# A change to a kernel

A Trainium2 kernel in raw Bass. Each change is traced through the code before it is run; then its result is given, and at the end why.

## The inputs

From the reference program:

~~~python
D_MODEL = 2048
BATCH = 1
SEQ = 256
DEPTH = 1
GRID_W = 64
CTX_LEN = 256
EPS = 1e-6
N_BRANCH = 3
N_MOD = 6
N_HEADS = 16
N_KV_HEADS = 4
HEAD_DIM = 128
GROUP = N_HEADS // N_KV_HEADS
ROPE_PAIRS = HEAD_DIM // 4
ROPE_THETA = 10000.0
Q_BLOCK = 128
Q_WIDTH = N_HEADS * HEAD_DIM
KV_WIDTH = N_KV_HEADS * HEAD_DIM
LRU_WIDTH = D_MODEL
LRU_BLOCKS = 16
LRU_BLOCK = LRU_WIDTH // LRU_BLOCKS
LRU_CONV = 4
LRU_C = 8.0
SC_WIDTH = D_MODEL
SC_CONV = 3
PEER_HEADS = 8
PEER_NKEYS = 128
PEER_EXPERTS = PEER_NKEYS * PEER_NKEYS
PEER_QDIM = 256
PEER_TOPK = 16
PEER_BLOCK = 64
IN_SPLITS = (Q_WIDTH, KV_WIDTH, KV_WIDTH, LRU_WIDTH, LRU_WIDTH, SC_WIDTH, SC_WIDTH, SC_WIDTH, N_BRANCH * D_MODEL)
IN_WIDTH = Q_WIDTH + 2 * KV_WIDTH + 2 * LRU_WIDTH + 3 * SC_WIDTH + N_BRANCH * D_MODEL
kernel_name = 'hybrid_dit_gqa_rglru_shortconv_peer'
~~~

The reference program's inputs, by name, type and shape:

~~~text
x: float32 [1, 256, 2048]
c: float32 [1, 2048]
ctx: float32 [1, 256, 2048]
c_ctx: float32 [2048]
w_mod: float32 [1, 2048, 12288]
b_mod: float32 [1, 12288]
norm_mix: float32 [1, 2048]
norm_ffn: float32 [1, 2048]
w_in: float32 [1, 2048, 19456]
q_norm: float32 [1, 128]
k_norm: float32 [1, 128]
lru_conv_w: float32 [1, 4, 2048]
lru_conv_b: float32 [1, 2048]
lru_wa: float32 [1, 2, 16, 128, 128]
lru_ba: float32 [1, 2, 2048]
lru_wx: float32 [1, 2, 16, 128, 128]
lru_bx: float32 [1, 2, 2048]
lru_lambda: float32 [1, 2, 2048]
sc_conv_w: float32 [1, 3, 2048]
sc_conv_b: float32 [1, 2048]
w_o_attn: float32 [1, 2048, 2048]
w_o_lru: float32 [1, 2048, 2048]
w_o_sc: float32 [1, 2048, 2048]
w_out: float32 [1, 2048, 2048]
peer_wq: float32 [1, 2048, 2048]
peer_k1: float32 [1, 8, 128, 128]
peer_k2: float32 [1, 8, 128, 128]
peer_u: float32 [1, 16384, 2048]
peer_v: float32 [1, 16384, 2048]
~~~

## The kernel

This version passes the check below. Parts that the changes do not touch are left out, as marked.

~~~python
import itertools
import numpy as np
import concourse.bass as bass
from concourse import mybir
from contextlib import ExitStack
F32 = mybir.dt.float32
F32R = mybir.dt.float32r
U32 = mybir.dt.uint32
ALU = mybir.AluOpType
ACT = mybir.ActivationFunctionType
AX = mybir.AxisListType
P = 128
D = 2048
KT = D // P
# ... lines 15 to 27 left out
RING = 4
# ... lines 29 to 53 left out
PW = _at
# ... lines 55 to 64 left out
    def __init__(self, sem, names, primed=False):
        self.sem, self.names, self.ahead, self.next = sem, list(names), len(names) if primed else 0, 0
# ... lines 67 to 74 left out
def build(nc, a_stream, a_params, a_consts, a_x, a_ctx, a_gates, a_gains, a_crow, a_wmod, a_bmod, a_gffn, a_keys, a_u, a_v, out):
    ctx = ExitStack()
    with ctx:
        m_dram = nc.dram_tensor("m_rows", [4, D], F32, kind="Internal").ap()
        m_flat = m_dram.rearrange("r (c n) -> (r c) n", n=P)
        def sem(name):
            return ctx.enter_context(nc.semaphore(name))
# ... lines 82 to 88 left out
        W = [sb(f"w{s}", s * HB, [P, HK, CW]) for s in range(RING)]
        R_SPLIT = RING * HB
# ... lines 91 to 105 left out
        R_C = 204800
        par = sb("par", R_C, [P, PW])
# ... lines 108 to 114 left out
        def pc(name, i=0, n=1):
            return par[:, PCOLS[name][0] + i:PCOLS[name][0] + i + n]
# ... lines 117 to 152 left out
        mcols = sb("mcols", R_D + 2240, [P, MT])
        mcb = sb("mcb", R_D + 2496, [P, MT])
        gcol = sb("gcol", R_D + 2752, [P, KT])
        fsq = sb("fsq", R_D + 2816, [P, 2, NW])
        kT = sb("kT", R_E, [P, KVH, 2 * T])
        vT = sb("vT", R_E + 8192, [P, 4, KVH * HD])
        o = R_BR
        kA = sb("kA", o, [P, 4, KVH * HD]); o += 8192
        kQ = sb("kQ", o, [P, 4, KVH * HD]); o += 8192
        kP = sb("kP", o, [P, 2, KVH * HD]); o += 4096
        cosk = sb("cosk", o, [P, 2, HD]); o += 1024
        sink = sb("sink", o, [P, 2, HD]); o += 1024
        gain = sb("gain", o, [P, 2, HD]); o += 1024
        kss = sb("kss", o, [P, 4 * KVH]); o += 64
        kri = sb("kri", o, [P, 4 * KVH]); o += 64
        o = R_HC
        qA = sb("qA", o, [P, 2, 4 * HD]); o += 4096
        qB = sb("qB", o, [P, 2, 4 * HD]); o += 4096
        pr = sb("pr", o, [P, 3, 2 * T]); o += 6144
        pT = sb("pT", o, [P, 2, 4, T]); o += 8192
        qT_ = sb("qT_", o, [P, 2, 4, T]); o += 8192
        peak = sb("peak", o, [P, 4]); o += 32
        bias_ = sb("bias", o, [P, 4]); o += 32
        psum_ = sb("psum", o, [P, 4]); o += 32
        pinv = sb("pinv", o, [P, 4]); o += 32
        qss = sb("qss", o, [P, 8]); o += 32
        qri = sb("qri", o, [P, 2, 8]); o += 64
        assert o <= R_HC + 32768
        cg = sb("cg", R_HC, [P, 2 * T])
        cu = sb("cu", R_HC + 2048, [P, 2, T + SC_TAPS - 1])
        cv = sb("cv", R_HC + 4128, [P, 2, T])
        cb = sb("cb", R_HC + 6176, [P, 2 * T])
        yf = pair("y", R_HC)
        x2 = sb("x2", R_HX, [P, 2, D])
        xm = sb("xm", R_E, [P, WIDE])
        hN = [sb(f"hN{t}", at, [P, D]) for t, at in enumerate((R_Y, R_HC + 24576))]
        hS = [sb(f"hS{t}", at, [P, D]) for t, at in enumerate((R_HX + 16384, R_HC + 16384))]
        hT = sb("hT", R_HC, [P, KT, T])
        NU, NV = 4, 8
        U = [sb(f"u{i}", R_HX + 16384 + 8192 * i, [P, D]) for i in range(NU)]
        WX = [sb(f"wx{s}", R_SPLIT + s * HB, [P, HK, CW]) for s in range(4)]
        V = [sb(f"v{i}", at, [P, D]) for i, at in enumerate(
            [R_Y + 16384, R_Y + 8192, 2 * HB, 3 * HB] + [R_SPLIT + 8192 * i for i in range(4)])]
        acc = sb("acc", R_HX + 16384 + 8192 * NU, [P, 2, D])
        WA = [sb(f"wa{s}", R_HX + 16384 + 8192 * NU + s * HB, [P, HK, CW]) for s in range(2)]
        m2r = sb("m2r", R_E + 16384, [P, D])
        m3r = sb("m3r", R_Y + 8192, [P, D])
        m4r = sb("m4r", R_BR, [P, D])
        gfr = sb("gfr", R_BR + 8192, [P, D])
        m5r = sb("m5r", R_HC + 16384, [P, D])
        o = R_Y + 24576
        keys = sb("keys", o, [P, 2, NKEYS]); o += 1024
        qT = sb("qT", o, [P, 3, 2, T]); o += 6144
        rep = sb("rep", o, [P, 2 * NKEYS]); o += 1024
        cand = sb("cand", o, [P, TOPK, TOPK]); o += 1024
        crep = sb("crep", o, [P, TOPK, TOPK]); o += 1024
        oh = sb("oh", o, [P, TOPK, TOPK]); o += 1024
        dg = sb("dg", o, [P, 4, P]); o += 2048
        tv = sb("tv", o, [P, 2, TOPK]); o += 128
        ti = sb("ti", o, [P, 2, TOPK], U32); o += 128
        tif = sb("tif", o, [P, 2, TOPK]); o += 128
        ts_ = sb("ts_", o, [P, TOPK]); o += 64
        tp = sb("tp", o, [P, TOPK], U32); o += 64
        tph = sb("tph", o, [P, 2, TOPK], U32); o += 128
        tpf = sb("tpf", o, [P, 2, TOPK]); o += 128
        te = sb("te", o, [P, 2, TOPK]); o += 128
        tn = sb("tn", o, [P, 8]); o += 32
        assert o <= R_E + 16384 + 3 * WIDE * 4
        o = R_D + 2848
        idx = sb("idx", o, [P, 2, 2, TOPK], U32); o += 256
        gate = sb("gate", o, [P, 2, TOPK]); o += 128
        dot = sb("dot", o, [P, 2, TOPK]); o += 128
        gw = sb("gw", o, [P, TOPK]); o += 64
        gs = sb("gs", o, [P, TOPK]); o += 64
        wt = sb("wt", o, [P, 2, TOPK]); o += 128
        assert o <= ARENA, o
        fst = sb("fst", R_D + 1184, [P, 8])
        junk2 = sb("junk2", R_E + 2048, [P, WIDE])
        ps = ctx.enter_context(nc.psum_tensor("ps", [P, 8, 2 * T], F32))
        arrived = [sem(f"arrived{s}") for s in range(RING)]
# ... lines 233 to 239 stand in the diff
        crow_in, brow_in, m_stored = sem("crow_in"), sem("brow_in"), sem("m_stored")
        rows_in = sem("rows_in")
        keys_in, stored = sem("keys_in"), sem("stored")
        wx_in = [sem(f"wx_in{s}") for s in range(4)]
        wa_in = [sem(f"wa_in{s}") for s in range(2)]
        u_in = [sem(f"u_in{i}") for i in range(NU)]
        v_in = [sem(f"v_in{i}") for i in range(NV)]
        A0 = Steps(sem("act_start"), ["sig", "ez"] + [f"ss{i}" for i in range(4)] + ["rt", "xn0", "xn1"])
        V0_ = Steps(sem("dve_start"), ["ones", "tiny", "eps", "st", "sh", "sl", "neg", "abs", "z2", "rz", "s", "s2", "q0"]
                    + [f"q{i}" for i in range(1, 8)] + ["s1", "mx", "sp", "c4", "c8", "rin"] + ["xn2", "xn3"])
        P0 = Steps(sem("pe_start"), [f"xT{k}" for k in range(KT)])
        MODS, MP = MOD_H // 4, 4
        FREED = (3, 4, 7, 8)
        mod_hi, mod_lo = sem("mod_hi"), sem("mod_lo")
        xt_copied = [sem("xt_dve"), sem("xt_act")]
        rows_copied, rows_turned = sem("rows_copied"), sem("rows_turned")
        VM = Steps(sem("dve_mod"), ["b0", "b1", "s0", "s1"])
        AH = Steps(sem("act_h"), ["vc", "hc", "hx"])
        VV = Steps(sem("dve_v"), ["x"])
        VH = Steps(sem("dve_h"), [f"lo_{w}" for w in "cx"])
        SIDES = (("c", hc, 0, 1), ("x", hx, T, 0))
        PL = Steps(sem("pe_lru"), [f"g{b}{d}{w}" for b in (0, 1) for d in (0, 1) for w in "ri"], primed=True)
        AD = Steps(sem("act_pad"), ["pad0", "pad1"], primed=True)
        AL = Steps(sem("act_lru"), ["gq"] + [w for b in (0, 1) for w in
                   [f"{w}{b}" for w in ("r0_", "i0_", "r1_", "i1_", "t0_", "t1_", "e0_", "e1_", "sq", "rc")] + ([] if b else ["gs"])], primed=True)
        VT = Steps(sem("dve_taps"), [f"tap{b}{k}" for b in (0, 1) for k in range(4)], primed=True)
        VL = Steps(sem("dve_lru"), [w for b in (0, 1) for w in [f"iu{b}"] + ([] if b else ["gp", "gx"])
                   + [f"{w}{b}" for w in ("n1", "n2", "a", "dq", "dr", "sf", "sc", "sx", "hs")] + ([] if b else ["gl"])
                   + [f"{w}{b}" for w in ("ly", "bh", "bl")]], primed=True)
        VZ = Steps(sem("dve_pad"), ["lru", "sc"])
        AO = [Steps(sem(f"act_out{b}"), ["sg"], primed=True) for b in range(3)]
        VO = [Steps(sem(f"dve_out{b}"), ["z"] + ["ya"] * (b > 0), primed=True) for b in range(3)]
        PY = Steps(sem("pe_y"), ["t"])
        AY = Steps(sem("act_y"), ["h0", "h1"])
        YL = Steps(sem("dve_y"), ["l0", "l1"])
        AC = Steps(sem("act_silu"), ["sig"])
        VY = Steps(sem("dve_silu"), ["s"])
        PT = Steps(sem("pe_mrows"), ["t"])
        VB = Steps(sem("dve_mrows"), ["b", "c", "g"])
        gains_in = sem("gains_in")
        k_squared, k_rooted, k_turned, k_stored, v_stored = (sem(f"k_{w}") for w in ("squared", "rooted", "turned", "stored", "values"))
        VK = Steps(sem("dve_keys"), ["ck", "sk0", "sk1", "cq", "sq0", "sq1", "ss", "rc", "n0", "g0", "n1", "g1"]
                   + [f"{w}{i}" for i in (2, 3) for w in ("n", "c", "s0", "s1", "a")])
        q_squared, q_rooted, q_turned, q_stored = (sem(f"q_{w}") for w in ("squared", "rooted", "turned", "stored"))
        VN = Steps(sem("dve_rope"), ["c0", "c1", "ss", "s00", "s01", "a0", "s10", "s11", "a1", "rc", "sc"])
        scored, p_turned, heads_done = sem("scored"), sem("p_turned"), sem("heads_done")
        exps_done, p_stored = sem("exps_done"), sem("p_stored")
        VQ = Steps(sem("dve_peaks"), ["mx", "nm"])
        VP = Steps(sem("dve_norms"), ["rs", "pn"])
        VH_ = Steps(sem("dve_heads"), ["hi", "lo"])
        AS = Steps(sem("act_sc"), ["cg0", "cg1"], primed=True)
        VS = Steps(sem("dve_sc"), [w for i in (0, 1) for w in [f"cu{i}"] + [f"k{k}{b}_{i}" for k in range(SC_TAPS) for b in (0, 1)] + [f"{w}{i}" for w in ("bg", "bh", "bl")]], primed=True)
        VW = Steps(sem("dve_wout"), [f"{w}{c}{t}" for c in (0, 1) for t in (0, 1) for w in ("m", "a")], primed=True)
        VF = Steps(sem("dve_ffn"), ["g1"] + [w for t in (0, 1) for w in (f"ss{t}", f"rc{t}", f"x{t}1", f"hm{t}", f"ha{t}")] + ["acc0"])
        first_half = sem("first_half")
        m5_masked, m5_spread, m5_in = sem("m5_masked"), sem("m5_spread"), sem("m5_in")
        AF = Steps(sem("act_ffn"), [f"sq{c}{t}" for c in range(NW - 1) for t in (0, 1)] + ["pre"]
                   + [w for t in (0, 1) for w in [f"sq{NW - 1}{t}", f"rt{t}", f"x{t}0"] + [f"h{k}_{t}" for k in range(KT)]])
        PF = Steps(sem("pe_ffn"), [f"t{k}_{t}" for t in (0, 1) for k in range(KT)])
        PQ = Steps(sem("pe_first"), ["a0", "b0", "b1"])
        VQ0 = Steps(sem("dve_first"), ["r0", "q0"])
        AQ0 = Steps(sem("act_first"), ["r1"])
        VI = Steps(sem("dve_indices"), ["ma0", "ia0", "mr0", "ma1", "ia1", "mr1", "cand", "ma2", "ia2", "mr2", "fi", "hi", "lo", "fp", "o1", "p1", "e1", "o2", "p2", "e2", "idx"])
        PR = Steps(sem("pe_route"), ["s0", "s1"])
        AR = Steps(sem("act_queries"), ["q"])
        AX_ = Steps(sem("act_gates"), ["ex0", "ex1"])
        top = [f"{w}{s}" for s in (0, 1) for w in ("ma", "ia", "mr", "mb", "ib")]
        VR = Steps(sem("dve_route"), [w + f"_{t}" for t in (0, 1) for w in top + ["cand", "ma2", "ia2", "mr2", "mb2", "ib2",
                   "fi", "nm", "hi", "lo", "fp", "o1", "p1", "e1", "o2", "p2", "e2", "idx", "rg", "gt"]])
        AG = Steps(sem("act_gelu"), ["sg0", "sg1"])
        AE = Steps(sem("act_experts"), [f"dg{t}{k}" for t in (0, 1) for k in range(TOPK)], primed=True)
        VE = Steps(sem("dve_experts"), [w for t in (0, 1) for w in [f"d{t}{k}" for k in range(TOPK)]
                   + [f"{w}{t}" for w in ("g1", "g2", "g3", "g4", "w")]], primed=True)
        VA = Steps(sem("dve_adds"), ["ac0", "ac1"], primed=True)
        PE_ = Steps(sem("pe_experts"), [f"v{t}{k}" for t in (0, 1) for k in range(TOPK)], primed=True)
        VX = Steps(sem("dve_last"), ["m", "o", "m1", "p1"] + [f"{w}{b}" for b in range(4) for w in "xo"])
        ON_DVE = (1, 3, 5, 7, 9, 11, 13)
        ON_PE = tuple(k for k in range(TOPK) if k not in ON_DVE)
        last_pe, last_dve, last_bank, last_dg = sem("last_pe"), sem("last_dve"), sem("last_bank"), sem("last_dg")
        def query_bank(h):
            return h if h < 4 else (4, 7)[h % 2]
        def last_used(k):
            return (last_dve, ON_DVE.index(k) + 1) if k in ON_DVE else (last_pe, ON_PE.index(k) + 1)
        PRIMED_V = [VT, VL] + VO + [VS, VW, VE, VA]
        PRIMED_A = [AD, AL] + AO + [AS, AE]
        PRIMED_P = [PL, PE_]
        block = ctx.enter_context(nc.Block())
        def apart(engine):
# ... lines 328 to 334 stand in the diff
                    .then_inc(arrived[s], 16)
            def by_pe(i0, i1):
                with sp.Fori(i0, i1) as i:
                    for s in range(RING):
                        sp.wait_ge(piece_used, i * (2 * RING) + 2 * (s - RING + 1))
                        load(i, s)
            for i in range(1, LRU0 // RING + 1):
                for s in (2, 0, 3, 1):
                    if s < 2:
                        sp.wait_ge(mod_lo, MP * (i - 1) + 2 * (s + 1))
                    else:
                        sp.wait_ge(piece_used, 8 * (i - 1) + 4 * s - 6)
                    sp.dma_start(W[s][:, :, :], a_stream[i * RING + s].rearrange("p (k n) -> p k n", n=CW)).then_inc(arrived[s], 16)
            with sp.Fori(LRU0 // RING + 1, WQ0 // RING + 1) as i:
                for s in range(RING):
                    sp.wait_ge(lo_done, i * (2 * RING) + 2 * (s - RING + 1 - LRU0))
                    load(i, s)
            sp.wait_ge(piece_used, 2 * WQ0 - 3)
            for s in range(4):
                sp.dma_start(WX[s][:, :, :], a_stream[WQ0 + 4 + s].rearrange("p (k n) -> p k n", n=CW)).then_inc(wx_in[s], 16)
            for h, of in ((4, 0), (6, 4), (7, 6)):
                for s in (0, 1):
                    sp.wait_ge(piece_used, 2 * (WQ0 + 2 * of + s + 1))
                    sp.dma_start(W[s][:, :, :], a_stream[WQ0 + 2 * h + s].rearrange("p (k n) -> p k n", n=CW)).then_inc(arrived[s], 16)
            sp.wait_ge(*VX.at(0, "o"))
            sp.wait_ge(v_in[NV - 1], PH * (2 * TOPK // NV) * 16)
            sp.dma_start(out[0], acc[:, 0, :]).then_inc(stored, 16)
            for b in range(4):
                sp.wait_ge(*VX.at(0, f"o{b}"))
                sp.dma_start(out[1][:, b * WIDE:(b + 1) * WIDE], acc[:, 1, b * WIDE:(b + 1) * WIDE]).then_inc(stored, 16)
            sp.wait_ge(stored, 80)
        @block.tensor
        def _(pe):
            for st_ in PRIMED_P:
                pe.sem_inc(st_.sem, st_.ahead)
            mm = nc.tensor.matmul
            def pieces(first, turn, per, p0, n):
                for p in range(p0, p0 + n):
                    pe.wait_ge(lo_done, turn * per + 2 * (first - LRU0) + p + 1)
                    yield (p - p0) * PIECE, wh[p % SPLITS], wl[p % SPLITS]
            def proj(first, turn, p0, outs, moving, per=8, part=range(4)):
                for p in part:
                    (k0, hi, lo), = pieces(first, turn, per, p0 + p, 1)
                    for kk in range(PIECE):
                        k = p * PIECE + kk
                        started = set()
                        for blk in (0, 1):
                            cols = slice(blk * P, (blk + 1) * P)
                            for w, parts in ((hi, (0, 1)), (lo, (0,))):
                                for i, src in enumerate(moving):
                                    bank, c0 = outs(blk, i)
                                    for part_ in parts:
                                        last = mm(ps[:, bank, c0:c0 + T], w[:, kk, cols], src[part_][:, k, :],
                                                  start=(k == 0 and bank not in started), stop=(k == KT - 1), skip_group_check=True)
                                        started.add(bank)
                    last.then_inc(piece_used, 1)
            def proj_both(first, turn, p0, banks, per=8, part=range(4)):
                for p in part:
                    (k0, hi, lo), = pieces(first, turn, per, p0 + p, 1)
                    for kk in range(PIECE):
                        k = p * PIECE + kk
                        for blk in (0, 1):
                            cols = slice(blk * P, (blk + 1) * P)
                            for n, (w, part_) in enumerate(((hi, 0), (hi, 1), (lo, 0))):
                                last = mm(ps[:, banks + blk, :].rearrange("p (s t) -> p s t", s=2), w[:, kk, cols], both[:, :, part_, k, :],
                                          start=(k == 0 and n == 0), stop=(k == KT - 1 and n == 2), skip_group_check=True)
                    last.then_inc(piece_used, 1)
            def tokens(first, turn, per, p0, outs, still):
                for p in range(4):
                    (k0, hi, lo), = pieces(first, turn, per, p0 + p, 1)
                    for kk in range(PIECE):
                        k = p * PIECE + kk
                        for t, (src, tile) in enumerate(still):
                            out_, first_in_bank = outs(t)
                            cols = slice(tile * P, (tile + 1) * P)
                            mm(out_, src[0][:, k, cols], hi[:, kk, :], start=(k == 0 and first_in_bank), stop=False, skip_group_check=True)
                            mm(out_, src[0][:, k, cols], lo[:, kk, :], start=False, stop=False, skip_group_check=True)
                            last = mm(out_, src[1][:, k, cols], hi[:, kk, :], start=False, stop=(k == KT - 1), skip_group_check=True)
                    last.then_inc(piece_used, 1)
            def wide(first, turn, per, p0, bank, src, part=range(8), still=None, free=True):
# ... lines 415 to 462 left out
            pe.wait_ge(par_in, 32)
# ... lines 464 to 674 left out
            def first_queries(k, t):
                q, kk = divmod(k, HK)
                if kk == 0 and t == 0:
                    pe.wait_ge(arrived[q], 16 * (WQ0 // RING + 1))
# ... lines 679 to 714 left out
            first_scores(1)
            def route(h):
                for q in (0, 1):
                    if h == 1:
                        w, in_, n = W[2 + q], arrived[2 + q], 16 * (WQ0 // RING + 1)
                    elif h < 4:
                        w, in_, n = WX[2 * h + q - 4], wx_in[2 * h + q - 4], 16
                    elif h == 5:
                        w, in_, n = WA[q], wa_in[q], 16
                    else:
                        w, in_, n = W[q], arrived[q], 16 * (WQ0 // RING + {4: 2, 6: 3, 7: 4}[h])
                    pe.wait_ge(in_, n)
                    if h > 5 and q == 0:
                        pe.wait_ge(*AR.at(h - 2, "q"))
                    for kk in range(HK):
                        k = q * HK + kk
                        for blk in (0, 1):
                            last = mm(ps[:, query_bank(h), blk * T:(blk + 1) * T], w[:, kk, blk * P:(blk + 1) * P], hT[:, k, :],
                                      start=(k == 0 and blk == 0), stop=(k == KT - 1), skip_group_check=True)
                    last.then_inc(piece_used, 2)
            def scores(h):
                pe.wait_ge(*AR.at(h, "q"))
                pe.wait_ge(*VR.at(h - 1, "ib1_1"))
                pe.wait_ge(keys_in, h * 16 + 16)
                for t in (0, 1):
                    for s in (0, 1):
                        last = mm(ps[:, 5 + t, s * NKEYS:(s + 1) * NKEYS], qT[:, h % 3, s, t * P:(t + 1) * P], keys[:, s, :],
                                  start=(s == 0), stop=True, skip_group_check=True)
                    last.then_inc(*PR.inc(f"s{t}"))
            def experts(h, t, scored=None):
                for k in range(TOPK):
                    n = t * TOPK + k
                    pe.wait_ge(v_in[n % NV], h * (2 * TOPK // NV * 16) + 16 * (n // NV + 1))
                    pe.wait_ge(*AE.at(h, f"dg{t}{k}"))
                    if k == 0:
                        pe.wait_ge(*(VA.at(h, "ac0") if t else VA.at(h - 1, "ac1")))
                    for b in range(4):
                        last = mm(ps[:, b, :], dg[:, k % 4, :], V[n % NV][:, b * 512:(b + 1) * 512],
                                  start=(k == 0), stop=(k == TOPK - 1))
                    last.then_inc(*PE_.inc(f"v{t}{k}"))
                    if scored is not None and k == TOPK // 2:
                        scores(scored)
            def last_half():
                pe.wait_ge(m5_in, 1)
                for j, k in enumerate(ON_PE):
                    n = TOPK + k
                    pe.wait_ge(v_in[n % NV], (PH - 1) * (2 * TOPK // NV * 16) + 16 * (n // NV + 1))
                    pe.wait_ge(last_dg, j + 1)
                    for b in range(4):
                        last = mm(ps[:, 4 + b, :], dg[:, j % 4, :], V[n % NV][:, b * 512:(b + 1) * 512], start=(j == 0), stop=(k == TOPK - 1))
                        if k == TOPK - 1:
                            last.then_inc(last_bank, 1)
                    if k < TOPK - 1:
                        last.then_inc(last_pe, 1)
            pe.wait_ge(*AF.at(0, f"h{KT - 1}_1"))
            route(1)
            route(2)
            scores(1)
            route(3)
            route(4)
            route(5)
            pe.wait_ge(*AR.at(3, "q"))
            def spread_m5():
                pe.wait_ge(*VR.at(PH - 1, "ib1_1"))
                pe.wait_ge(*AR.at(PH - 1, "q"))
                pe.wait_ge(m5_masked, 1)
                for b in range(4):
                    last = mm(ps[:, 4 + b, :], ones[0:MT, :], m5r[0:MT, b * WIDE:(b + 1) * WIDE], start=True, stop=True)
                last.then_inc(m5_spread, 1)
            for h in range(PH):
                if h == PH - 1:
                    spread_m5()
                experts(h, 0)
                if 6 <= h + 4 < PH:
                    route(h + 4)
                if h + 1 < PH:
                    experts(h, 1, h + 2 if h + 2 < PH else None)
            last_half()
        @block.scalar
        def _(act):
# ... lines 795 to 803 stand in the diff
                act.wait_ge(arrived[p // 2], 16 * (c + 1))
                if c:
                    act.wait_ge(piece_used, 8 * (c - 1) + FREED[p])
                fn(wh[m % SPLITS][:, :, :], W[p // 2][:, p % 2 * PIECE:(p % 2 + 1) * PIECE, :], ACT.Copy).then_inc(mod_hi, 1)
            def tiles(c):
                act.wait_ge(*VM.at(c, "s1"))
                for k in (2 * c, 2 * c + 1):
                    for w, to, at, v in SIDES:
                        x, scale, bias = xT[:, k, at:at + T], mcol[:, KT + k, v:v + 1], mcol[:, k, v:v + 1]
                        if w == "c":
                            fn(x, x, ACT.Identity, scale=scale, bias=bias).then_inc(*AH.inc("vc"))
                            act.wait_ge(*AH.at(k, "vc"))
                        else:
                            act.wait_ge(*VV.at(k, "x"))
                        fn(to[0][:, k, :], x, ACT.Copy).then_inc(*AH.inc("h" + w))
            for m in range(4):
                mod_split(m)
            act.dma_start(xs[:, 0:2, :], a_ctx.rearrange("(t p) d -> p t d", p=P)).then_inc(xs_in, 16)
            act.dma_start(xs[:, 2:4, :], a_x.rearrange("(t p) d -> p t d", p=P)).then_inc(xs_in, 16)
            act.wait_ge(*V0_.at(0, "abs"))
            fn(lm[2][:, :], lm[1][:, :], ACT.Exp, scale=-1.0).then_inc(*A0.inc("ez"))
            for m in range(4, 8):
                mod_split(m)
            act.wait_ge(xs_in, 32)
            for i in range(4):
                if i:
                    act.wait_ge(*A0.at(0, f"ss{i - 1}"))
                fn(junk[:, :], xs[:, i, :], ACT.Square, accum_out=ssq[:, i:i + 1]).then_inc(*A0.inc(f"ss{i}"))
                mod_split(8 + i)
            act.wait_ge(*A0.at(0, "ss3"))
            act.wait_ge(*V0_.at(0, "eps"))
            fn(rin0[:, :], ssq[:, :], ACT.Sqrt, scale=1.0 / D, bias=tiny[:, 1:2]).then_inc(*A0.inc("rt"))
            mod_split(12)
            act.wait_ge(*V0_.at(0, "rin"))
            for i in (0, 1):
                fn(xs[:, i, :], xs[:, i, :], ACT.Copy, scale=rin0[:, i:i + 1]).then_inc(*A0.inc(f"xn{i}"))
                mod_split(13 + i)
            mod_split(15)
            for k in range(1, KT, 2):
                act.wait_ge(*P0.at(0, f"xT{k}"))
                fn(xT[:, k, :], ps[:, 4 + k % 4, :], ACT.Copy).then_inc(xt_copied[1], 1)
            def split(first, turn, per, p, slots=None):
                s, q = (p // 2) % RING, p % 2
                act.wait_ge(arrived[s], turn * (per * 2) + 16 * ((first + p // 2) // RING + 1))
                if slots:
                    fn(slots[p - 12][:, :, :], W[s][:, q * PIECE:(q + 1) * PIECE, :], ACT.Copy).then_inc(hi_done, 1)
                    return
                act.wait_ge(piece_used, turn * per + (2 * first + p - SPLITS + 1))
                fn(wh[p % SPLITS][:, :, :], W[s][:, q * PIECE:(q + 1) * PIECE, :], ACT.Copy).then_inc(hi_done, 1)
            for c in range(4, MODS):
                for p in range(4):
                    mod_split(MP * c + p)
                for i in {4: (0, 1), 5: (2, 3), 6: (4, 5)}.get(c, ()):
                    tiles(i)
            split(LRU0, 0, 0, 0)
            split(LRU0, 0, 0, 1)
            tiles(MODS - 2)
            split(LRU0, 0, 0, 2)
            tiles(MODS - 1)
            split(LRU0, 0, 0, 3)
            act.wait_ge(*VZ.at(0, "lru"))
            act.dma_start(wg[:, :, :, :], a_gates[0].rearrange("p (b g n) -> p b g n", b=2, g=4)).then_inc(wg_in, 16)
            split(LRU0, 0, 0, AHEAD - 1)
            split(LRU0, 0, 0, 5)
            split(LRU0, 0, 0, 6)
            def pads(j, used):
                act.wait_ge(piece_used, used)
                for b in (0, 1):
                    act.wait_ge(*VT.at(j - 1, f"tap{b}3"))
                    fn(pad[:, b, :, LRU_TAPS // 2:LRU_TAPS // 2 + T], ps[:, b, :].rearrange("p (s t) -> p s t", s=2), ACT.Copy)\
                        .then_inc(*AD.inc(f"pad{b}"))
            pads(0, 2 * LRU0 + 4)
            split(LRU0, 0, 0, 7)
            def lru_turn(j, more):
                def gates(b):
                    for d in (0, 1):
                        for w, name in enumerate(("ba", "bx")):
                            act.wait_ge(*PL.at(j, f"g{b}{d}{'ri'[w]}"))
                            fn(ps[:, 3 + 2 * w + d, :], ps[:, 3 + 2 * w + d, :], ACT.Sigmoid,
                               bias=par[:, bass.ds(j * 2 + (PCOLS[name][0] + d * KT + b), 1)]).then_inc(*AL.inc(f"{'ri'[w]}{d}_{b}"))
# ... lines 884 to 1124 left out
            def turn(h):
                more = h + 1 < PH
                diagonals(h, 0, h + 1 if more else None)
                gelus(h, 1)
                if h + 4 < PH:
                    queries(h + 4)
                if h + 2 < PH:
                    load_keys(h + 2)
                if more:
                    diagonals(h, 1, h + 1)
                    gelus(h + 1, 0)
            act.wait_ge(piece_used, 2 * (WQ0 + 2))
            fn(dg[:, 2:4, :], ps[:, 3, 0:CW].rearrange("p (s n) -> p s n", s=2), ACT.Copy).then_inc(*AQ0.inc("r1"))
            act.wait_ge(*PQ.at(0, "b1"))
            fn(qT[:, 0, :, P:T], ps[:, 2, CW:2 * CW].rearrange("p (s n) -> p s n", s=2), ACT.Copy).then_inc(*AR.inc("q"))
            queries(1)
            load_keys(1)
            queries(2)
            gates(0, 1)
            queries(3)
            gelus(0, 0)
            for h in range(PH):
                turn(h)
            act.wait_ge(*VE.at(PH - 1, "w1"))
            for j, k in enumerate(ON_PE):
                act.wait_ge(*(last_used(ON_PE[j - 4]) if j >= 4 else PE_.at(PH - 1, f"v0{TOPK - 4 + j}")))
                fn(dg[:, j % 4, :], ident, ACT.Copy, scale=wt[:, 1, k:k + 1]).then_inc(last_dg, 1)
        @block.vector
        def _(dve):
            for st_ in PRIMED_V:
                dve.sem_inc(st_.sem, st_.ahead)
            tt, tsc, stt = nc.vector.tensor_tensor, nc.vector.tensor_scalar, nc.vector.scalar_tensor_tensor
            nc.vector.memset(ones[:, :], 1.0).then_inc(*V0_.inc("ones"))
            nc.vector.memset(tiny[:, 0:1], TINY).then_inc(*V0_.inc("tiny"))
            nc.vector.memset(tiny[:, 1:2], EPS).then_inc(*V0_.inc("eps"))
            dve.wait_ge(*A0.at(0, "sig"))
            tt(sT[:, :, :].rearrange("p k v -> p (k v)"), sig0[:, :], pc("c", 0, 2 * KT), ALU.mult).then_inc(*V0_.inc("st"))
            dve.wait_ge(*V0_.at(0, "st"))
            def low(first, turn, per, p, extra=False):
                s, q = (p // 2) % RING, p % 2
                dve.wait_ge(hi_done, turn * per + (2 * (first - LRU0) + p + 1))
                if extra:
                    tt(el[p - 12][:, :, :], W[s][:, q * PIECE:(q + 1) * PIECE, :], eh[p - 12][:, :, :].bitcast(F32), ALU.subtract).then_inc(lo_done, 1)
                    return
                tt(wl[p % SPLITS][:, :, :], W[s][:, q * PIECE:(q + 1) * PIECE, :], wh[p % SPLITS][:, :, :].bitcast(F32), ALU.subtract)\
                    .then_inc(lo_done, 1)
            def mod_low(m):
                c, p = divmod(m, MP)
                dve.wait_ge(mod_hi, m + 1)
                tt(wl[m % SPLITS][:, :, :], W[p // 2][:, p % 2 * PIECE:(p % 2 + 1) * PIECE, :], wh[m % SPLITS][:, :, :].bitcast(F32), ALU.subtract)\
                    .then_inc(mod_lo, 1)
            def mod_rows(c):
                if c >= 2:
                    dve.wait_ge(rows_turned, c - 1)
                dve.wait_ge(piece_used, 8 * c + 8)
                nc.vector.tensor_copy(mrow[0:4, c % 2, 0:CW], ps[0:4, 2 * (c % 2), 0:CW]).then_inc(rows_copied, 1)
                nc.vector.tensor_copy(mrow[0:2, c % 2, CW:2 * CW], ps[0:2, 2 * (c % 2) + 1, 0:CW]).then_inc(rows_copied, 1)
            def mod_cols(c):
                dve.wait_ge(rows_turned, c + 1)
                got = ps[:, 4, 0:8].rearrange("p (b v) -> p b v", v=4)
                shift, scale = mcol[:, 2 * c:2 * c + 2, :], mcol[:, KT + 2 * c:KT + 2 * c + 2, :]
                wide_ = lambda x: x.unsqueeze(2).to_broadcast([P, 2, 2])
                tt(shift, got[:, :, 0:2], wide_(pc("b_mod", 2 * c, 2)), ALU.add).then_inc(*VM.inc("b0"))
                stt(scale, ps[:, 4, 8:12].rearrange("p (b v) -> p b v", v=2), 1.0, wide_(pc("b_mod", KT + 2 * c, 2)), ALU.add, ALU.add).then_inc(*VM.inc("b1"))
                dve.wait_ge(*VM.at(c, "b1"))
                tt(shift, shift, got[:, :, 2:4], ALU.add).then_inc(*VM.inc("s0"))
                tt(scale, scale, wide_(pc("norm_mix", 2 * c, 2)), ALU.mult).then_inc(*VM.inc("s1"))
            def values_x(c):
                dve.wait_ge(*VM.at(c, "s1"))
                for k in (2 * c, 2 * c + 1):
                    x = xT[:, k, T:2 * T]
                    tsc(x, x, mcol[:, KT + k, 0:1], mcol[:, k, 0:1], ALU.mult, ALU.add).then_inc(*VV.inc("x"))
            def tile_lows(c):
                for k in (2 * c, 2 * c + 1):
                    for w, to, at, v in SIDES:
                        dve.wait_ge(*AH.at(k, "h" + w))
                        tt(to[1][:, k, :], xT[:, k, at:at + T], to[0][:, k, :].bitcast(F32), ALU.subtract).then_inc(*VH.inc("lo_" + w))
            nc.vector.tensor_copy(sS[:, :, 0:2], sT[:, :, :]).then_inc(*V0_.inc("sh"))
            dve.wait_ge(*V0_.at(0, "sh"))
            tt(sS[:, :, 2:4], sT[:, :, :], sS[:, :, 0:2].bitcast(F32), ALU.subtract).then_inc(*V0_.inc("sl"))
# ... lines 1205 to 1210 stand in the diff
            dve.wait_ge(*A0.at(0, "ez"))
            tsc(lm[3][:, :], lm[2][:, :], 2.0, None, ALU.add).then_inc(*V0_.inc("z2"))
            dve.wait_ge(*V0_.at(0, "z2"))
            nc.vector.reciprocal(lm[3][:, :], lm[3][:, :]).then_inc(*V0_.inc("rz"))
            dve.wait_ge(*V0_.at(0, "rz"))
            tt(lm[2][:, :], lm[2][:, :], lm[3][:, :], ALU.mult).then_inc(*V0_.inc("s"))
            dve.wait_ge(*V0_.at(0, "s"))
            tt(lm[3][:, :], lm[2][:, :], lm[2][:, :], ALU.mult).then_inc(*V0_.inc("s2"))
            dve.wait_ge(*V0_.at(0, "s2"))
            tsc(lm[4][:, :], lm[3][:, :], 1.0 / 17, None, ALU.mult).then_inc(*V0_.inc("q0"))
            for i in range(1, 8):
                dve.wait_ge(*V0_.at(0, f"q{i - 1}"))
                stt(lm[4][:, :], lm[4][:, :], 1.0 / (17 - 2 * i), lm[3][:, :], ALU.add, ALU.mult).then_inc(*V0_.inc(f"q{i}"))
            dve.wait_ge(*V0_.at(0, "q7"))
            stt(lm[4][:, :], lm[4][:, :], 1.0, lm[2][:, :], ALU.add, ALU.mult).then_inc(*V0_.inc("s1"))
            tsc(lm[5][:, :], lm[0][:, :], 0.0, None, ALU.max).then_inc(*V0_.inc("mx"))
            dve.wait_ge(*V0_.at(0, "mx"))
            stt(lm[5][:, :], lm[4][:, :], 2.0, lm[5][:, :], ALU.mult, ALU.add).then_inc(*V0_.inc("sp"))
            dve.wait_ge(*V0_.at(0, "sp"))
            tsc(cof[:, 0, :], lm[5][:, :], 4.0, None, ALU.mult).then_inc(*V0_.inc("c4"))
            tsc(cof[:, 1, :], lm[5][:, :], -8.0, None, ALU.mult).then_inc(*V0_.inc("c8"))
            mod_rows(0)
            for m in range(MP, 3 * MP):
                mod_low(m)
            mod_cols(0)
            mod_rows(1)
            dve.wait_ge(*A0.at(0, "rt"))
            nc.vector.reciprocal(rin0[:, :], rin0[:, :]).then_inc(*V0_.inc("rin"))
            dve.wait_ge(*V0_.at(0, "rin"))
            mod_low(3 * MP)
            for i in (2, 3):
                tsc(xs[:, i, :], xs[:, i, :], rin0[:, i:i + 1], None, ALU.mult).then_inc(*V0_.inc(f"xn{i}"))
                mod_low(3 * MP + i - 1)
            mod_low(3 * MP + 3)
            mod_cols(1)
            mod_rows(2)
            mod_rows(3)
            for k in range(0, KT, 2):
                dve.wait_ge(*P0.at(0, f"xT{k}"))
                nc.vector.tensor_copy(xT[:, k, :], ps[:, 4 + k % 4, :]).then_inc(xt_copied[0], 1)
            dve.wait_ge(xt_copied[1], KT // 2)
            dve.wait_ge(xt_copied[0], KT // 2)
            for c in range(4, MODS):
                for p in range(4):
                    mod_low(MP * c + p)
                if c == 4:
                    mod_cols(2)
                mod_cols(c - 1)
                for i in {4: (0, 1), 5: (2, 3), 6: (4, 5)}.get(c, ()):
                    values_x(i)
                for i in {5: (0, 1), 6: (2, 3), 7: (4, 5)}.get(c, ()):
                    tile_lows(i)
                if c < MODS - 1:
                    mod_rows(c)
            values_x(MODS - 2)
            low(LRU0, 0, 0, 0)
            low(LRU0, 0, 0, 1)
            mod_rows(MODS - 1)
            tile_lows(MODS - 2)
            mod_cols(MODS - 1)
            values_x(MODS - 1)
            low(LRU0, 0, 0, 2)
            tile_lows(MODS - 1)
            low(LRU0, 0, 0, 3)
            dve.wait_ge(*VH.at(KT - 1, "lo_x"))
            nc.vector.memset(pad[:, :, :, :], 0.0).then_inc(*VZ.inc("lru"))
            def taps(j, b):
                dve.wait_ge(*AD.at(j, f"pad{b}"))
                dve.wait_ge(*PL.at(j - 1, f"g{b}1i"))
                dve.wait_ge(*VL.at(j - 1, f"iu{b}"))
                uv = ub[:, b, :].rearrange("p (s t) -> p s t", s=2)
                for k in range(LRU_TAPS):
                    wk = par[:, bass.ds(j * 2 + (PCOLS["lru_w"][0] + k * KT + b), 1)]
                    if k == 0:
                        tsc(uv, pad[:, b, :, 0:T], wk, par[:, bass.ds(j * 2 + (PCOLS["lru_b"][0] + b), 1)],
                            ALU.mult, ALU.add).then_inc(*VT.inc(f"tap{b}0"))
                    else:
                        dve.wait_ge(*VT.at(j, f"tap{b}{k - 1}"))
                        stt(uv, pad[:, b, :, k:k + T], wk, uv, ALU.mult, ALU.add).then_inc(*VT.inc(f"tap{b}{k}"))
            def driven(j, b):
# ... lines 1291 to 1417 left out
            dve.wait_ge(par_in, 32)
# ... lines 1419 to 1541 left out
            for i in range(NCH // 2):
                for w in (0, 1):
# ... lines 1544 to 1553 left out
                    for k in range(SC_TAPS):
                        if k:
                            dve.wait_ge(*VS.at(i, f"k{k - 1}1_{w}"))
                        for b in (0, 1):
                            wk = par[:, bass.ds(i * 4 + (PCOLS["sc_w"][0] + k * KT + 2 * w + b), 1)]
                            if k == 0:
                                tsc(cv[:, b, :], cu[:, b, 0:T], wk, par[:, bass.ds(i * 4 + (PCOLS["sc_b"][0] + 2 * w + b), 1)],
# ... lines 1561 to 1575 left out
            def beside(j):
                if j == 1:
# ... lines 1578 to 1581 left out
                    tt(mcb[:, :], mcols[:, :], pc("b_rest", 0, MT), ALU.add).then_inc(*VB.inc("c"))
                    dve.wait_ge(*VB.at(0, "c"))
                    stt(gcol[:, :], mcb[:, 2 * KT:3 * KT], 1.0, pc("norm_ffn", 0, KT), ALU.add, ALU.mult).then_inc(*VB.inc("g"))
# ... lines 1585 to 1942 left out
~~~

## The check

Each version is built for the chip and then run in the instruction-level simulator with its race detector on. The run must end, and the outputs must be finite and agree with the reference within bounds. A version can fail by a data race, a semaphore race, a deadlock, NaN or inf, wrong values, a read of memory that it has not written, or a refusal by the build. The simulator fills memory that was never written with NaN and refuses most reads of bytes that still belong to an earlier tile. The race detector takes semaphore waits and drains, with what follows from them, as order. Queue order serves between TensorE's matmuls and transposes, except in the row-tile case below; on another engine it does not order a compute instruction's write after an earlier compute instruction's read, whatever the distance. It also counts as data races, when nothing orders them, two engines on one PSUM bank and 32-partition quadrant, reads included; two matmuls from different row tiles of one tiling mode into one bank and quadrant; and two Pool instructions in which different Q7 cores both read or both write the same 16 partitions, the cores being counted from each operand's start partition. A wait on an engine's compute instruction covers its earlier compute instructions. Most reads of SBUF or PSUM bytes last written under another tensor's name are refused, padding included.

## Change 1, to the kernel above

~~~diff
--- before.py
+++ after.py
@@ -233,7 +233,7 @@
         piece_used = sem("piece_used")
         hi_done, lo_done = sem("hi_done"), sem("lo_done")
         apart_count = [sem("apart_dve"), sem("apart_pool")]
-        par_in, xs_in = sem("par_in"), sem("xs_in")
+        c_in, par_in, xs_in = sem("c_in"), sem("par_in"), sem("xs_in")
         wg_in, x2_in, m_in = sem("wg_in"), sem("x2_in"), sem("m_in")
         mr_in = [sem(f"mr_in{i}") for i in range(NM)]
         products_done, m2_in = sem("products_done"), sem("m2_in")
@@ -328,7 +328,7 @@
             engine.sem_inc(apart_count[engine is nc.gpsimd], 1)
         @block.sync
         def _(sp):
-            for s in range(RING):
+            for s in (2, 0, 3, 1):
                 sp.dma_start(W[s][:, :, :], a_stream[s].rearrange("p (k n) -> p k n", n=CW)).then_inc(arrived[s], 16)
             def load(i, s):
                 sp.dma_start(W[s][:, :, :], a_stream[bass.ds(i * RING + s, 1), :, :].rearrange("o p (k n) -> (o p) k n", n=CW))\
@@ -795,9 +795,10 @@
             for st_ in PRIMED_A:
                 act.sem_inc(st_.sem, st_.ahead)
             fn = nc.scalar.activation
-            act.dma_start(par[:, :], a_params).then_inc(par_in, 16)
+            act.dma_start(pc("c", 0, 2 * KT), a_params[:, 0:2 * KT]).then_inc(c_in, 16)
+            act.dma_start(par[:, 2 * KT:PW], a_params[:, 2 * KT:PW]).then_inc(par_in, 16)
             act.dma_start(con[:, :], a_consts).then_inc(par_in, 16)
-            act.wait_ge(par_in, 32)
+            act.wait_ge(c_in, 16)
             fn(sig0[:, :], pc("c", 0, 2 * KT), ACT.Sigmoid).then_inc(*A0.inc("sig"))
             def mod_split(m):
                 c, p = divmod(m, MP)
@@ -1205,6 +1206,7 @@
             for m in range(MP):
                 mod_low(m)
             lam = pc("lam", 0, 2 * KT)
+            dve.wait_ge(par_in, 32)
             tsc(lm[0][:, :], lam, -1.0, None, ALU.mult).then_inc(*V0_.inc("neg"))
             dve.wait_ge(*V0_.at(0, "neg"))
             tt(lm[1][:, :], lm[0][:, :], lam, ALU.max).then_inc(*V0_.inc("abs"))
~~~

### Trace

1. The diff by hunk.
 - Hunk 1 adds the semaphore `c_in`; `par_in` and `xs_in` stay.
 - Hunk 2 issues the first `W[s]` loads in the order 2, 0, 3, 1, on `arrived[s]`.
 - Hunk 3 splits the `par` load into columns 0:32 (`c_in`) and 32:PW (`par_in`). `con` stays on `par_in`. ScalarE waits `c_in` at 16 instead of `par_in` at 32.
 - Hunk 4 adds `dve.wait_ge(par_in, 32)` before the first read of `lam`.

2. Semaphore count. The printed list comes to about 120 names plus `NM` of `mr_in`, plus any in omitted lines. The Trainium skill's overview gives 256 per NeuronCore, of which some are reserved; one more name leaves room on the printed count.

3. Load order. Can the order of the four opening loads matter? Each writes its own `W[s]` from `a_stream[s]` and adds 16 to its own `arrived[s]`. There is no wait between them. `mod_split(0)` waits `arrived[0]` at 16 and `mod_split(4)` still waits `arrived[p // 2]` at 32. The next loads, for i=1, already run in the order 2, 0, 3, 1: slot 2 waits `piece_used` at 0+8-6 = 2, slot 0 waits `mod_lo` at 2, slot 3 waits `piece_used` at 6, slot 1 waits `mod_lo` at 4. None of these counts depends on the opening order, and no slot has two loads in flight: slot 2's second load follows PE work on chunk 0, which came through ScalarE's split of an arrived `W`. In chunk 0, `mod_split` pieces 0 to 3 use `W[0]` and `W[1]`. Slots 2 and 3 are read by parts left out, whose waits the diff leaves alone. The order closes.

4. The split itself. `KT` = 16, so `2 * KT` = 32 columns, 128 bytes per partition. The destination is `pc("c", 0, 32)`, which is `par[:, PCOLS["c"][0] : +32]`. The source is columns 0:32. Do the two pieces cover all of `par`? They do if `PCOLS["c"][0]` is 0; the table stands in lines 29 to 53, left out. A nonzero start would place wrong bytes under `c`, but no printed line gives one. Both DMAs go from the ACT queue to SBUF with a contiguous last dim and equal shapes, which is legal.

5. Counts. `par_in` gets 16 from the rest of `par` and 16 from `con`, 32 in all. A wait at 32 needs both in full, so the mixing warned of in the DMA page of the Trainium skill (another DMA's engine completions filling an intermediate count) cannot arise. `c_in` gets only 16, from one DMA, and is waited at 16. No wait can be met by the wrong increments.

6. ScalarE after the weaker wait. `sig0` reads `pc("c", 0, 32)`, covered by `c_in`. Next come `mod_split(0)` to `(3)`, reading `W` into `wh`, and the two `xs` DMAs. Neither touches `par` or `con`. Then `act.wait_ge(*V0_.at(0, "abs"))`. On VectorE, "abs" follows the new wait for 32, so everything ScalarE does later is ordered after all of `par` and `con`: the `bias=par[...]` of the gates and the `ident` reads in the last diagonals.

7. VectorE before its new wait. The memsets write `ones` and `tiny`. The `st` multiply reads `sig0` and `pc("c")` behind A0 "sig", which follows `c_in`. `sh`, `sl` and `mod_low(0)` to `(3)` read `sT`, `sS`, `W`, `wh`. Then `lam` comes behind `par_in` at 32. `b_mod`, `norm_mix`, `norm_ffn`, the LRU and short-convolution columns all come later in program order.

8. Can the new VectorE wait block for ever? Its two DMAs are issued by ScalarE ahead of its first wait and need nothing from VectorE. ScalarE waits for "abs" only after issuing them. No cycle.

9. TensorE keeps `pe.wait_ge(par_in, 32)`, which still includes `con`. The silu operand reaches TensorE through `sT` and `sS`, written by VectorE. Its reads between lines 464 and 674 and the Pool block are left out, and nothing printed there relied on ScalarE's old wait.

10. Weighing. No printed read lost its cover. The riskiest new access is ScalarE's later use of `par` and `con` without its own wait; `act.wait_ge(*V0_.at(0, "abs"))` behind `dve.wait_ge(par_in, 32)` closes it. What remains open is the unseen start of `c` and any unseen Pool read. The forecast is a pass.

Verdict before the run: it passes the check (chance of passing: 90 in 100).

### Result

The version passed the check.

## Why change 1 passed

A near version failed with a data race:

~~~text
RaceCondition: Single-core race (core 0)
READ(par_73) without proper synchronization with prior op WRITE(par_73) that updates par_in to 16, but this READ only waited on par_in >= 0. The prior op is SDMA packets on HWDGE queue of Activation (qActDynamicHW) engines 0,1,2,3,4,5,6,7,8,9,10,11,12,13,14,15 (#1 on engine 0).
Prior Instruction I-7561 : ACT DMACopy out=[dt.float32@par_73_set+32:[[400, 128], [1, 368]]] in=[dt.float32@in_params_set+32:[[400, 128], [1, 368]]] queue=qActDynamicHW mode=Copy oob_is_err=True cce_op=AluOpType.bypass single_packet=False ant_dge_precooked=True  update:S[par_in]+=16
[cut]
~~~

From that version to this one:

~~~diff
--- before.py
+++ after.py
@@ -1207,4 +1207,5 @@
                 mod_low(m)
             lam = pc("lam", 0, 2 * KT)
+            dve.wait_ge(par_in, 32)
             tsc(lm[0][:, :], lam, -1.0, None, ALU.mult).then_inc(*V0_.inc("neg"))
             dve.wait_ge(*V0_.at(0, "neg"))
~~~

The weak place is VectorE's first read of `par` beyond column 32. In the kernel before the change, ScalarE ran `act.wait_ge(par_in, 32)` before the sigmoid. VectorE's `dve.wait_ge(*A0.at(0, "sig"))` therefore carried the arrival of all of `par` and `con`. Now ScalarE waits only `c_in` at 16, so "sig" vouches for the 32 `c` columns alone, and `lam` lies in the other DMA. The added `dve.wait_ge(par_in, 32)` stands directly before `tsc(lm[0][:, :], lam, ...)`.

The near version differs by that line only. Its message names the write `par_73_set+32` of 368 columns, updating `par_in` to 16, and a read that "only waited on par_in >= 0". The reader is cut off; it is likely that `tsc` on `lam`. The later printed `dve.wait_ge(par_in, 32)` comes after this read and cannot help it.

The deciding rule is in the check, and the Trainium skill's DMA page supports it: only the full completion count says that data has landed. Two DMAs add 16 each to `par_in`, so 32 requires both. ScalarE's later reads follow through its wait on "abs", which VectorE issues after the new wait.

On a chip. No chip run of this version is shown, and a pass in the simulator leaves that open.

The trace in hindsight. Step 7 decided it: it placed `lam` "behind `par_in` at 32" and found only `c` read earlier. Step 6 carries that to ScalarE correctly. One reason in step 3 is wrong, though its conclusion stands. The counts hold on recount: 2, 2, 6 and 4 for the second loads, 32 for `arrived[0]`, 32 for `par_in`.

Step 3's reason for slot 2, "came through ScalarE's split of an arrived `W`", does not hold: `mod_split` reads only `W[0]` and `W[1]`, not `W[2]`. `FREED = (3, 4, 7, 8)` also suggests that the first two counts of `piece_used` come from pieces that are not split. What orders the two loads of slot 2 is the reader's own wait, in left-out lines. Steps 4 and 9 also name left-out lines. The message gives `par` 400 columns, and 32 + 368 = 400. The pass settles, for the simulator, the start of `c` and the unseen reads of `par`.

To carry over. When one load is split and an engine's wait is narrowed to the first part, list the other engines that took the old wait second-hand through that engine's semaphore. Check that each has a full-count wait, its own or one that it inherits through another semaphore, before its first read of the rest.
